# A change to a kernel

A Trainium2 kernel in raw Bass. Each change is traced through the code before it is run; then its result is given, and at the end why.

## The inputs

From the reference program:

~~~python
D_MODEL = 1024
BATCH = 1
SEQ = 256
DEPTH = 1
N_MEM = 256
D_MIX = D_MODEL
D_MLSTM = D_MIX // 2
N_MLSTM_HEADS = 4
MLSTM_HEAD_DIM = D_MLSTM // N_MLSTM_HEADS
MLSTM_CHUNK = 128
CONV_WIDTH = 5
D_GMLP = D_MIX - D_MLSTM
N_GMLP_GROUPS = 4
GMLP_GROUP_DIM = D_GMLP // N_GMLP_GROUPS
GMLP_CHUNK = 128
N_GATES = 4 * N_MLSTM_HEADS
PROJ_COLS = 4 * D_MLSTM + N_GATES + 2 * D_GMLP
N_XATTN_HEADS = 4
XATTN_HEAD_DIM = D_MODEL // N_XATTN_HEADS
N_EXPERT_GROUPS = 4
EXPERTS_PER_GROUP = 8
N_EXPERTS = N_EXPERT_GROUPS * EXPERTS_PER_GROUP
TOP_K_IN_GROUP = 2
D_EXPERT = D_MODEL // 2
MOE_BLOCK = 128
RMS_EPS = 1e-6
LN_EPS = 1e-5
NEG_INIT = -1e30
DEPTH_2 = 2
GRID_W = 64
CTX_LEN = 256
D_MIX_2 = D_MODEL
W_F = D_MIX_2 // 4
W_ATT = D_MIX_2 // 4
W_CONV = D_MIX_2 // 4
W_POOL = D_MIX_2 // 4
HEAD_DIM = 64
N_HEADS = W_ATT // HEAD_DIM
N_KV_HEADS = N_HEADS // 2
GQA = N_HEADS // N_KV_HEADS
KV_DIM = N_KV_HEADS * HEAD_DIM
ATT_SCALE = HEAD_DIM ** -0.5
ROPE_FREQS = HEAD_DIM // 4
def setup_inputs(seed=0):
    out = dict(first_inputs(seed))
    for name, value in second_inputs(seed + 1).items():
        if name != "x":
            out[name + "_2"] = value
    return out
def setup_inputs(seed=0):
    import zlib
    import numpy as np
    out = dict(_drawn_inputs(seed))
    spreads = {}
    factors = {'conv_b': 8.0,
     'ln_v_b': 4.162,
     'b_rg': 8.0,
     'b_re': 4.991,
     'ctx_2': 7.166,
     'b_mod_2': 2.791,
     'q_gain_2': 8.0,
     'k_gain_2': 8.0,
     'conv_b_2': 8.0,
     'pool_scale_2': 4.25}
    for name, (base, spread) in spreads.items():
        noise = np.random.default_rng([zlib.crc32(name.encode()), seed]).standard_normal(out[name].shape)
        drawn = base * np.exp(spread * noise) if base else spread * noise
        out[name] = __import__('jax').numpy.asarray(drawn.astype(out[name].dtype))
    for name, factor in factors.items():
        out[name] = (out[name] * factor).astype(out[name].dtype)
    return out
~~~

## The kernel

This version passes the check below. Parts that the changes do not touch are left out, as marked.

~~~python
from contextlib import ExitStack
import concourse.bass as bass
from concourse import mybir
F32 = mybir.dt.float32
I32 = mybir.dt.int32
F32R = mybir.dt.float32r
ALU = mybir.AluOpType
ACT = mybir.ActivationFunctionType
AX = mybir.AxisListType
P = 128
D = 1024
KT = D // P
S = 256
TT = S // P
NH = 4
DM = 512
NE = 32
NG = 4
EPG = NE // NG
FE = 512
C = 64
A = 2 * S
AP_ = A + C
RMS_EPS, LN_EPS = 1e-6, 1e-5
BIG = 1e30
SLOTS = 4
CW = 4096
QW = CW // 4
HD2 = 64
W2 = 256
QK_SCALE = 128.0 ** -0.5
X_SCALE = 256.0 ** -0.5
A_SCALE = 64.0 ** -0.5
# ... lines 34 to 40 left out
NORMS = ["ss1", "ss2", "ss3", "ss4", "ss5", "0ss", "1ss"]
SQ_BASE = {name: 4 * n for n, name in enumerate(NORMS)}
H_BASE = {name: 8 * n for n, name in enumerate(NORMS)}
MOD0_SPLIT, MOD1_SPLIT = 4, (1, 4)
ORDER = [(f"x{g}", "a") for g in range(4)] + [("vec1", "v"), ("ss1", "a"), ("qk0", "a"), ("qk1", "a")]
# ... lines 46 to 52 left out
def modulation_groups(L, c0, c1):
    names = []
    for c in range(c0, c1):
        names += [f"mr{L}{c}"] + ([f"mt{L}{c - 1}"] if c else [])
    return names + ([f"mt{L}5"] if c1 == 6 else [])
# ... lines 58 to 73 left out
LOOP_AT = len(ORDER)
# ... lines 75 to 77 left out
for L in range(2):
    R = 2 - L
# ... lines 80 to 102 left out
INDEX = {name: n for n, (name, _) in enumerate(ORDER)}
def drained_by(name):
    n = INDEX[name]
    who = ORDER[n][1]
    return who, sum(1 for _, w in ORDER[:n + 1] if w == who)
def first_and_second_block(nc, t):
    w_in, w_in2 = t["w_in"][0], t["w_in_2"]
    def rows(w, c0, n):
        return w[:, c0:c0 + n].rearrange("(k p) n -> p k n", p=P)
    before, after = [], []
    for i, (c0, last) in enumerate([(0, "qk1"), (512, "qk3"), (1024, "v1"), (1536, "o1"), (2576, "gv1"),
                                    (2064, "gu1")]):
# ... lines 115 to 117 left out
    def mod_chunks(L, c0, c1):
        return [(f"mod{L}{i}", [(0, rows(t["w_mod_2"][L], 512 * i, 512))], f"mr{L}{i}") for i in range(c0, c1)]
# ... lines 120 to 125 left out
    for L in range(2):
        lasts = [f"{L}qkv{2 * L + 1}", f"{L}uf0", f"{L}b1", f"{L}h1", f"{L}up{1 - L}", f"{L}zp1"]
        for i, last in enumerate(lasts):
            after.append((f"{L}in{i}", [(0, rows(w_in2[L], 512 * i, min(512, 2816 - 512 * i)))], last))
        after.append((f"{L}const", [(0, t["const2"]), (WF0, rows(t["w_fourier_2"][L], 0, W2))], f"{L}wf1"))
        if L == 0:
            after.append(("0pc", [], "0co1"))
        after += [(f"{L}px", [], f"{L}xP7"), (f"{L}pT", [], f"{L}xo1")]
        after += [(f"{L}wout{i}", [(0, rows(t["w_out_2"][L], 512 * i, 512))], f"{L}out{4 * i + 3}")
                  for i in range(2)]
    NB = len(before)
    experts = ["G0", "U0"] + [f"{m}{e - (m == 'D')}" for e in range(1, NE) for m in "GUD"] + [f"D{NE - 1}"]
    def expert_slot(m, parity):
        return {"G": (0, 3)[parity], "U": 1, "D": 2}[m]
    place = {c[0]: n % SLOTS for n, c in enumerate(before)}
    place.update({name: expert_slot(name[0], int(name[1:]) % 2) for name in experts})
    place.update({c[0]: n % SLOTS for n, c in enumerate(after)})
    count = [0] * SLOTS
    landed = {}
    for name, pieces in [c[:2] for c in before] + [(e, [0]) for e in experts] + [c[:2] for c in after]:
        count[place[name]] += 16 * len(pieces)
        landed[name] = count[place[name]]
    with ExitStack() as ctx:
        def sb(name, shape, dt=F32):
            return ctx.enter_context(nc.sbuf_tensor(name, shape, dt))
        def sem(name):
            return ctx.enter_context(nc.semaphore(name))
        ring = sb("ring", [P, SLOTS, CW])
# ... lines 154 to 158 left out
        X = sb("X", [P, 2, KT, S])
        H = sb("H", [P, 2, KT, S])
        AR = 14368
# ... lines 162 to 183 left out
        bank = [ctx.enter_context(nc.psum_tensor(f"bank{i}", [P, 512], F32)) for i in range(8)]
        eb = [bank[(i + LOOP_AT - 1) % 8] for i in range(8)]
        def slot(name, k=KT, n=512, c0=0):
            return ring[:, place[name], c0:c0 + k * n].rearrange("p (k n) -> p k n", k=k)
        ident, trf, trb = c1[:, ID0:ID0 + P], c1[:, TRF0:TRF0 + P], c1[:, TRB0:TRB0 + P]
# ... lines 189 to 191 left out
        def view(at, cols, **dims):
            v = ar[:, at:at + cols]
            names = " ".join(dims)
            last = dict(list(dims.items())[:-1])
            return v.rearrange(f"p ({names}) -> p {names}", **last) if len(dims) > 1 else v
        qkp = view(0, 2080, k=8, s=260)
        W = view(0, 2048, u=16, s=128)
# ... lines 199 to 207 left out
        E = view(12320, 2048, u=16, s=128)
        WT = E
# ... lines 210 to 259 left out
        w_loaded = [sem(f"w_loaded{i}") for i in range(SLOTS)]
        psum_full = sem("psum_full")
        a_drained = sem("a_drained")
        v_drained = sem("v_drained")
# ... lines 264 to 293 left out
        XE, GF, UF, TH, AC, AF, AT, YF, YB, TF, YS = range(11)
        slow = [sem(f"slow_{n}") for n in ("window", "gate", "up", "tanh", "act", "act_turned", "actT",
                                           "down", "y", "y_turned", "yT")]
        chain_s = sem("chain_s")
        s_loaded = sem("s_loaded")
        def v1(a, k=0):
            return vT[:, a + k:a + k + 1]
        def v2(a, k=0):
            return vT[:, NV1 + a + k:NV1 + a + k + 1]
        def attention_room(L):
            pc = ring[:, place["0pc"], :]
            return (pc[:, 0:2048].rearrange("p (t h m) -> p t h m", t=2, h=4),
                    pc[:, 2048:4096].rearrange("p (h m s) -> p h m s", h=4, m=2),
                    ring[:, place[f"{L}px"], :].rearrange("p (t h m) -> p t h m", t=2, h=4),
                    ring[:, place[f"{L}pT"], :].rearrange("p (h m s) -> p h m s", h=4, m=4))
        def full(eng, name):
            eng.wait_ge(psum_full, INDEX[name] + 1)
            return bank[INDEX[name] % 8]
        def emptied(eng, name):
            who, n = drained_by(name)
            eng.wait_ge(a_drained if who == "a" else v_drained, n)
        def chunk_number(m, e):
            if not isinstance(e, int):
                return e * 3 + {"G": -1, "U": 0, "D": 4}[m]
            return experts.index(f"{m}{e}")
        def quarter(m, parity, q):
            return ring[:, expert_slot(m, parity), q * QW:q * QW + QW]
        def each_expert(eng, first, last, step, **kw):
            with eng.Fori(first // 2, (last + 1) // 2) as i:
                for j in range(2):
                    step(i * 2 + j, j, **kw)
        def weights(eng, name):
            eng.wait_ge(w_loaded[place[name]], landed[name])
        def tiles(a, pat):
            return a.rearrange(pat, p=P)
# ... lines 329 to 345 left out
        def everywhere(a, shape):
            return a.unsqueeze(0).broadcast_to(shape)
# ... lines 348 to 365 left out
        def _(sp):
            sp.dma_start(xin, t["x"][0].rearrange("(t p) n -> p t n", p=P)).then_inc(ld_x, 16)
            occupant = {}
            def load(name, pieces, release):
                old = occupant.get(place[name])
                if old and pieces:
                    if old[0] in experts:
                        split(int(old[0][1:]), old[0][0])
                    else:
                        sp.wait_ge(psum_full, INDEX[old[1]] + 1)
                for c0, src in pieces:
                    k, m = (src.shape[1], src.shape[2]) if len(src.shape) == 3 else (1, src.shape[1])
                    dst = ring[:, place[name], c0:c0 + k * m]
                    if len(src.shape) == 3:
                        dst = dst.rearrange("p (k n) -> p k n", k=k)
                    sp.dma_start(dst, src).then_inc(w_loaded[place[name]], 16)
                occupant[place[name]] = (name, release)
            def split(e, m):
                sp.wait_ge(lo_done[0], chunk_number(m, e) + 1)
                sp.wait_ge(lo_done[3], chunk_number(m, e) + 1)
            wsrc = {"G": t["w_gate"][0], "U": t["w_up"][0], "D": t["w_down"][0]}
            def expert(m, e):
                return wsrc[m][bass.ds(e, 1)].rearrange("a (k p) n -> p (a k) n", p=P)
            load(*before[0])
            sp.wait_ge(ld_vec1, 16 * len(vec1_loads))
            sp.dma_start(memin, t["mem"][0].rearrange("(t p) n -> p t n", p=P)).then_inc(ld_mem, 16)
            load(*before[1])
            sp.dma_start(ctxin, t["ctx_2"][0].rearrange("(t p) n -> p t n", p=P)).then_inc(ld_ctx, 16)
            sp.wait_ge(ld_vec2, 16 * len(vec2_loads))
            for name, pieces, release in before[2:]:
                load(name, pieces, release)
            for name in experts[:5]:
                load(name, [(0, expert(name[0], int(name[1:])))], None)
            def load_step(e, parity):
                for m, f, par in (("G", e, parity), ("U", e, parity), ("D", e - 1, 1 - parity)):
                    split(f - (2 if m == "G" else 1), m)
                    k = 4 if m == "D" else 8
                    at_ = expert_slot(m, par)
                    sp.dma_start(ring[:, at_, :].rearrange("p (k n) -> p k n", k=k), expert(m, f))\
                        .then_inc(w_loaded[at_], 16)
            each_expert(sp, 2, NE - 1, load_step)
            for name in (f"G{NE - 2}", f"G{NE - 1}", f"U{NE - 1}", f"D{NE - 2}"):
                occupant[place[name]] = (name, None)
            load(experts[-1], [(0, expert("D", NE - 1))], None)
            load(*after[0])
            load(*after[1])
            sp.wait_ge(win_ready, 2)
            rows_max = sp.value_load(mxc[0:1, 0:1], min_val=0, max_val=S)
            with sp.If(rows_max > C):
                sp.wait_ge(ys_ready, NE)
                with sp.Fori(0, NE) as e:
                    sp.wait_ge(slow[XE], e * 4 + 1)
                    for m, k in (("G", 8), ("U", 8), ("D", 4)):
                        sp.dma_start(ring[:, "GUD".index(m), :].rearrange("p (k n) -> p k n", k=k),
                                     expert(m, e)).then_inc(s_loaded, 16)
                sp.wait_ge(slow[YS], NE * 4)
            for name, pieces, release in after[2:]:
                load(name, pieces, release)
            for half in range(2):
                emptied(sp, f"fin{2 * half + 1}")
                c = slice(512 * half, 512 * half + 512)
                sp.dma_start(t["out"][0].rearrange("(t p) n -> p t n", p=P)[:, :, c], outb[:, :, c])\
                    .then_inc(stored, 16)
            sp.wait_ge(stored, 32)
        @block.gpsimd
        def _(gp):
            for dst, src in vec2_loads:
                gp.dma_start(dst, src).then_inc(ld_vec2, 16)
            gp.wait_ge(v_chain, 1)
            for dst, src in misc_loads:
                gp.dma_start(dst, src).then_inc(ld_misc, 16)
            def split_first(m, e, parity):
                gp.wait_ge(hi_done[0], chunk_number(m, e) + 1)
                gp.tensor_tensor(w_lo[:, 0, :], quarter(m, parity, 0), w_hi[:, 0, :].bitcast(F32), ALU.subtract)\
                    .then_inc(lo_done[0], 1)
            def split_step(e, parity):
                split_first("G", e, parity)
                split_first("U", e, parity)
                split_first("D", e - 1, 1 - parity)
            split_first("G", 0, 0)
            split_first("U", 0, 0)
            split_step(1, 1)
            each_expert(gp, 2, NE - 1, split_step)
            split_first("D", NE - 1, 1)
        @block.tensor
        def _(pe):
            at = [0]
            last = [None]
            def group(name):
                n = at[0]
                assert ORDER[n][0] == name, (ORDER[n][0], name)
                if n >= 8 and not LOOP_AT <= n < LOOP_AT + 8:
                    emptied(pe, ORDER[n - 8][0])
                at[0] += 1
                return bank[n % 8]
            def mm(o, lhsT, rhs, start=True, stop=True):
                last[0] = pe.matmul(o, lhsT, rhs, start=start, stop=stop)
            def turn(o, a):
                last[0] = pe.transpose(o, a, ident[0:a.shape[0], 0:a.shape[0]])
            def filled():
                last[0].then_inc(psum_full, 1)
            def turn_tokens(prefix, src):
                for g in range(4):
                    b = group(f"{prefix}{g}")
                    for k in range(2):
                        for tt in range(TT):
                            kk = 2 * g + k
                            turn(b[:, k * S + tt * P:k * S + tt * P + P], src[:, tt, kk * P:kk * P + P])
                    filled()
            def norm_sum(name, sq, streams=1):
                b = group(name)
                for k in range(KT):
                    if k % 2 == 0:
                        pe.wait_ge(sq_ready, SQ_BASE[name] + k // 2 + 1)
                    rhs = sq[:, k] if streams == 1 else sq[:, :, k]
                    o = b[:, 0:S] if streams == 1 else b[:, :].rearrange("p (r s) -> p r s", r=2)
                    mm(o, ones, rhs, k == 0, k == KT - 1)
                filled()
            def tile_ready(norm, k):
                pe.wait_ge(h_ready, H_BASE[norm] + k + 1)
            def to_channels(names, w, h, norm=None):
                for g, name in enumerate(names):
                    b = group(name)
                    for j in range(2):
                        m = 2 * g + j
                        for k in range(KT):
                            if norm and m == 0:
                                tile_ready(norm, k)
                            mm(b[:, j * S:j * S + S], w[:, k, m * P:m * P + P], h[:, k], k == 0, k == KT - 1)
                    filled()
            def to_tokens(names, w, h):
                for tt, name in enumerate(names):
                    b = group(name)
                    for k in range(KT):
                        mm(b[:, :], h[:, k, tt * P:tt * P + P], w[:, k], k == 0, k == KT - 1)
                    filled()
# ... lines 502 to 509 left out
            norm_sum("ss1", h)
            weights(pe, "in0")
            to_channels(["qk0", "qk1"], slot("in0"), h, "ss1")
            pe.wait_ge(ld_mem, 16)
            turn_tokens("mem", memin)
# ... lines 515 to 520 left out
            filled()
            weights(pe, "in1")
            to_channels(["qk2", "qk3"], slot("in1"), h)
            pe.wait_ge(ld_gates, 16 * len(gate_loads))
            pe.wait_ge(ld_misc, 16 * len(misc_loads))
# ... lines 526 to 534 left out
            for c, n in ((2, "v"), (3, "o"), (4, "gv"), (5, "gu")):
                weights(pe, f"in{c}")
                to_tokens([f"{n}0", f"{n}1"], slot(f"in{c}"), h)
            for c in range(2):
                weights(pe, f"kv{c}")
                to_channels([f"km{2 * c}", f"km{2 * c + 1}"], slot(f"kv{c}"), H[:, 1], "ss2" if c == 0 else None)
            pe.wait_ge(lf_ready, 1)
            b = group("bcum")
# ... lines 543 to 551 left out
            for c in range(2):
                weights(pe, f"kv{c + 2}")
                to_tokens([f"vm{2 * c}", f"vm{2 * c + 1}"], slot(f"kv{c + 2}"), H[:, 1])
            pe.wait_ge(dmx_ready, 1)
            b = group("mxb")
# ... lines 557 to 562 left out
            def modulation(L, c0, c1):
                def turned(c):
                    emptied(pe, f"mr{L}{c}")
                    b = group(f"mt{L}{c}")
                    for m in range(4):
                        turn(b[:, 2 * m:2 * m + 2], mrow[L][:, c % 2, m * P:m * P + P])
                    filled()
                pe.wait_ge(sc_ready, 1)
                for c in range(c0, c1):
                    weights(pe, f"mod{L}{c}")
                    w = slot(f"mod{L}{c}")
                    b = group(f"mr{L}{c}")
                    for k in range(KT):
# ... lines 576 to 649 left out
            for c in range(2):
                weights(pe, f"wout{c}")
                to_channels([f"wo{2 * c}", f"wo{2 * c + 1}"], slot(f"wout{c}"), yT)
            norm_sum("ss3", H[:, 0])
            for c in range(2):
                weights(pe, f"wq{c}")
                to_channels([f"xq{2 * c}", f"xq{2 * c + 1}"], slot(f"wq{c}"), H[:, 0],
                            "ss3" if c == 0 else None)
            emptied(pe, "xq3")
# ... lines 659 to 684 left out
            for c in range(2):
                weights(pe, f"wox{c}")
                to_channels([f"xw{2 * c}", f"xw{2 * c + 1}"], slot(f"wox{c}"), oTx)
            norm_sum("ss4", H[:, 0])
            b = group("lg")
# ... lines 690 to 733 left out
            def qkv_columns(L, r, tt, waits):
                w = slot(f"{L}in0")
                c0 = 256 if L == 1 and r == 1 else 0
                b = group(f"{L}qkv{2 * r + tt}")
                for k in range(KT):
                    if waits:
                        pe.wait_ge(h_ready, H_BASE[f"{L}ss"] + 8 * r + k + 1)
                    mm(b[:, c0:512], H[:, r, k, tt * P:tt * P + P], w[:, k, c0:512], k == 0, k == KT - 1)
                filled()
# ... lines 743 to 756 left out
            def turn_rows(src, banks, done):
                for k in range(4 * len(banks)):
                    ins = pe.transpose(banks[k // 4][:, (k % 4) * P:(k % 4) * P + P], src[:, k * P:k * P + P], ident)
                ins.then_inc(done, 1)
            def expert_step(e, parity=0, gate=True, down1=True, up1=True, y2=True, again=3):
                if gate:
                    pe.wait_ge(x_lo_ready, e + 1)
                    if up1:
                        pe.wait_ge(g_out, e)
                    project("G", e, x_hl, eb[0:1])
                if up1:
                    pe.wait_ge(u_out, e)
                    if again:
                        pe.wait_ge(u_summed, e - 1)
                    turn_rows(uS, eb[5:6], u_turned)
                if gate:
                    project("U", e, x_hl, eb[1:2])
                if y2:
                    pe.wait_ge(y_out, e - 1)
                    if again == 3:
                        pe.wait_ge(ys_ready, e - 2)
                    turn_rows(yS, eb[6:8], y_turned)
                if gate:
                    pe.wait_ge(g_out, e + 1)
                    if up1:
                        pe.wait_ge(g_summed, e)
                    turn_rows(gS, eb[4:5], g_turned)
                if down1:
                    pe.wait_ge(a_lo_ready, e)
                    project("D", e - 1, a_hl, eb[2:4])
            expert_step(0, down1=False, up1=False, y2=False)
            expert_step(1, y2=False, again=False)
            expert_step(2, again=2)
            expert_step(3)
            each_expert(pe, 4, NE - 1, expert_step)
            expert_step(NE, gate=False)
            expert_step(NE + 1, gate=False, down1=False, up1=False)
            pe.wait_ge(ctx_ready, 1)
            weights(pe, "0in0")
            qkv_columns(0, 1, 0, False)
            pe.wait_ge(win_ready, 2)
            rows_max = pe.value_load(mxc[0:1, 0:1], min_val=0, max_val=S)
            with pe.If(rows_max > C):
                def hold():
                    pe.matmul(eb[4][:, 0:1], ident, ones[:, 0:1], start=True, stop=True)
                def all_rows(bk, w, done):
                    for k in range(KT):
                        ins = pe.matmul(bk[0:C, :], sx[:, k, :], w[:, k], start=(k == 0), stop=(k == KT - 1))
                    ins.then_inc(done, 1)
                with pe.Fori(0, NE) as e:
                    for q in range(4):
                        pe.wait_ge(slow[XE], e * 4 + (q + 1))
                        if q == 0:
                            pe.wait_ge(s_loaded, e * 48 + 48)
                        all_rows(eb[0], ring[:, 0, :].rearrange("p (k n) -> p k n", k=8), slow[GF])
                        all_rows(eb[2], ring[:, 1, :].rearrange("p (k n) -> p k n", k=8), slow[UF])
                        pe.wait_ge(slow[AC], e * 4 + (q + 1))
                        hold()
                        for k in range(4):
                            ins = pe.transpose(eb[4][:, k * C:k * C + C], sac[:, k * P:k * P + P], ident[0:C, 0:C])
                        ins.then_inc(slow[AF], 1)
                        pe.wait_ge(slow[AT], e * 4 + (q + 1))
                        w = ring[:, 2, :].rearrange("p (k n) -> p k n", k=4)
                        for half in range(2):
                            for k in range(4):
                                ins = pe.matmul(eb[5 + half][0:C, :], sacT[:, k, :],
                                                w[:, k, half * 512:half * 512 + 512], start=(k == 0), stop=(k == 3))
                        ins.then_inc(slow[YF], 1)
                        pe.wait_ge(slow[YB], e * 4 + (q + 1))
                        hold()
                        for k in range(KT):
                            ins = pe.transpose(eb[7][:, k * C:k * C + C], sy[:, k * P:k * P + P], ident[0:C, 0:C])
                        ins.then_inc(slow[TF], 1)
                pe.wait_ge(slow[YS], NE * 4)
            pe.wait_ge(ys_ready, NE)
            for g in range(2):
                b = group(f"pw{g}")
                for j in range(2):
                    for tt in range(TT):
                        turn(b[:, j * S + tt * P:j * S + tt * P + P], Pw[:, tt, (2 * g + j) * P:(2 * g + j) * P + P])
                filled()
            for g in range(8):
                st, half = divmod(g, 2)
                b = group(f"yt{g}")
                for j in range(4):
                    turn(b[:, j * P:j * P + P], ys[:, 4 * half + j, st * P:st * P + P])
                filled()
            emptied(pe, "pw1")
            emptied(pe, "yt6")
            emptied(pe, "yt7")
            for g in range(4):
                b = group(f"co{g}")
                for j in range(2):
                    for a in range(4):
                        kk = 2 * g + j
                        mm(b[:, j * S:j * S + S], yk[a][:, kk * P:kk * P + P], PwT[:, a, :], a == 0, a == 3)
                filled()
            norm_sum("ss5", H[:, 0])
            def turn_result(half):
                for tt in range(TT):
                    b = group(f"fin{2 * half + tt}")
                    for j in range(4):
                        turn(b[:, j * P:j * P + P], X[:, 0, 4 * half + j, tt * P:tt * P + P])
                    filled()
            for L in range(2):
                R = 2 - L
                pc2, pcT2, px2, pT2 = attention_room(L)
                def wide(name, w, m):
                    b = group(f"{L}{name}")
                    for k in range(KT):
                        if R == 2:
                            mm(b[:, :].rearrange("p (r s) -> p r s", r=2), w[:, k, m * P:m * P + P],
                               H[:, :, k], k == 0, k == KT - 1)
                        else:
                            mm(b[:, 0:S], w[:, k, m * P:m * P + P], H[:, 0, k], k == 0, k == KT - 1)
                    filled()
                def tokens2(name, w, streams):
                    for r in streams:
                        b = group(f"{L}{name}{r}")
                        for tt in range(TT):
                            for k in range(KT):
                                mm(b[:, tt * W2:tt * W2 + W2], H[:, r, k, tt * P:tt * P + P], w[:, k, :],
                                   k == 0, k == KT - 1)
                        filled()
                if L == 1:
                    weights(pe, "1in0")
                if L == 0:
                    qkv_columns(L, 1, 1, False)
                    norm_sum("0ss", H[:, 0])
                    weights(pe, "0in1")
                    tokens2("uf", slot("0in1")[:, :, 256:512], (1,))
                    qkv_columns(L, 0, 0, True)
                    qkv_columns(L, 0, 1, False)
                else:
                    norm_sum("1ss", H, 2)
                    for r in range(2):
                        qkv_columns(L, r, 0, True)
                        qkv_columns(L, r, 1, False)
                weights(pe, f"{L}in1")
                w = slot(f"{L}in1")
                wide("za0", w, 0)
                wide("za1", w, 1)
                tokens2("uf", w[:, :, 256:512], (0,))
                weights(pe, f"{L}in2")
                w = slot(f"{L}in2")
                for i, n in enumerate(("zf0", "zf1", "b0", "b1")):
                    wide(n, w, i)
                weights(pe, f"{L}in3")
                w = slot(f"{L}in3")
                for i, n in enumerate(("c0", "c1", "h0", "h1")):
                    wide(n, w, i)
                weights(pe, f"{L}in4")
                w = slot(f"{L}in4")
                wide("zc0", w, 0)
                wide("zc1", w, 1)
                tokens2("up", w[:, :, 256:512], range(R))
                weights(pe, f"{L}in5")
                w = slot(f"{L}in5", KT, 256)
                wide("zp0", w, 0)
                wide("zp1", w, 1)
# ... lines 917 to 933 left out
                for g in range(8):
# ... lines 935 to 937 left out
                    filled()
                weights(pe, f"{L}const")
                cc = ring[:, place[f"{L}const"], :]
                dft = cc[:, DFT0:DFT0 + 1024].rearrange("p (t n) -> p t n", t=2)
# ... lines 942 to 967 left out
                def both(b):
                    return b[:, 0:R * S]
# ... lines 970 to 1016 left out
                for c in range(2):
                    weights(pe, f"{L}wout{c}")
                    w = slot(f"{L}wout{c}")
                    for m in range(4):
                        if L == 1 and 4 * c + m == 6:
# ... lines 1022 to 1032 left out
        def _(act):
            n = [0]
            def link(ins):
                n[0] += 1
                ins.then_inc(a_chain, 1)
                act.wait_ge(a_chain, n[0])
# ... lines 1039 to 1043 left out
            def take(name, dst, src=None, func=ACT.Copy, **kw):
                b = full(act, name)
                src = b[:, :] if src is None else src(b)
                act.activation(dst, src, func, **kw).then_inc(a_drained, 1)
            def flat(v):
                return v.rearrange("p a b -> p (a b)")
            def root(name, n=S):
                n_ = NORMS.index(name)
                act.activation(sm[:, 1192 + n_:1193 + n_], eps, ACT.Sqrt)
                if H_BASE[name]:
                    act.wait_ge(h_ready, H_BASE[name])
                take(name, flat(sd)[:, 0:n], lambda b: b[:, 0:n], ACT.Sqrt, scale=1.0 / D, bias=eps[:, 0:1])
            eps, eps_ln = sm[:, 1190:1191], sm[:, 1191:1192]
            def take_qk(g):
                take(f"qk{g}", qkp[:, 2 * g:2 * g + 2, 2:2 + S], lambda b: b[:, :].rearrange("p (k s) -> p k s", k=2))
# ... lines 1059 to 1097 left out
            def take_modulation(L, c0, c1):
                for name in modulation_groups(L, c0, c1):
                    c = int(name[3])
                    if name[1] == "r":
                        if c >= 2:
                            full(act, f"mt{L}{c - 2}")
                        take(name, mrow[L][:, c % 2, :], lambda b: b[0:2, :])
                    else:
                        take(name, modr[:, L, 8 * c:8 * c + 8], lambda b: b[:, 0:8])
# ... lines 1107 to 1124 left out
            def softmax_exp(names, heads, p, width, base, col):
                for g, name in enumerate(names):
                    b = full(act, name)
                    act.wait_ge(mx_ready, base + g + 1)
                    for j in range(heads):
                        tt, hh = g % TT, heads * (g // TT) + j
                        ins = act.activation(p[:, tt, hh, :], b[:, j * width:j * width + width], ACT.Exp,
                                             scale=col[2], bias=sm[:, col[0] + 4 * tt + hh:col[0] + 4 * tt + hh + 1],
                                             accum_out=sm[:, col[1] + 4 * tt + hh:col[1] + 4 * tt + hh + 1])
                        if j == heads - 1:
                            ins.then_inc(a_drained, 1)
# ... lines 1136 to 1153 left out
            def split_hi(m, e, parity, between=None):
                name = None if not isinstance(e, int) else f"{m}{e}"
                at_ = expert_slot(m, parity)
                if name:
                    weights(act, name)
                elif m == "G":
                    act.wait_ge(w_loaded[at_], landed[f"G{parity}"] + (e - parity) * 8)
# ... lines 1161 to 1172 left out
            def starts_at(e, q):
                return act.value_load(win[0:1, bass.ds(e + q * NE, 1)], min_val=0, max_val=A)
            def chunk_out(m, e, dst, banks, again, turned, out):
                act.wait_ge(used[3], chunk_number(m, e) + 1)
                if again:
                    act.wait_ge(turned, e)
                for b_, o in enumerate(banks):
                    ins = act.activation(dst[:, b_ * 512:b_ * 512 + 512], o[:, :], ACT.Copy)
                ins.then_inc(out, 1)
            def rows_hi(e):
                w0 = starts_at(e, 0)
                act.activation(x_hl[:, :, 0:C], xs[:, :, bass.ds(w0, C)], ACT.Copy).then_inc(x_hi_ready, 1)
            def scalar_step(e, parity, gate=True, one=True, two=True, more=True, again=3):
                if gate and not (isinstance(e, int) and e == 0):
                    split_hi("G", e, parity)
                if two:
                    chunk_out("D", e - 2, yS, eb[2:4], again == 3, y_turned, y_out)
                if one:
                    act.wait_ge(g_summed, e)
                    if two:
                        act.wait_ge(act_mid, e - 1)
                    act.activation(th, gT, ACT.Tanh, scale=0.5).then_inc(tanh_ready, 1)
                if gate:
                    split_hi("U", e, parity)
                    chunk_out("G", e, gS, eb[0:1], one, g_turned, g_out)
                def act_hi():
                    act.wait_ge(act_ready, e)
                    if two:
                        act.wait_ge(used[3], chunk_number("D", e - 2) + 1)
                    act.activation(a_hl[:, :, 0:C], aT, ACT.Copy).then_inc(a_hi_ready, 1)
                if one:
                    split_hi("D", e - 1, 1 - parity, act_hi)
                if gate:
                    if more:
                        act.wait_ge(used[3], chunk_number("U", e) + 1)
                        rows_hi(e + 1)
                    chunk_out("U", e, uS, eb[1:2], one, u_turned, u_out)
            emptied(act, "xs7")
            rows_hi(0)
            scalar_step(0, 0, one=False, two=False)
            scalar_step(1, 1, two=False)
            scalar_step(2, 0, again=2)
            scalar_step(3, 1)
            each_expert(act, 4, NE - 3, scalar_step)
            scalar_step(NE - 2, 0)
            scalar_step(NE - 1, 1, more=False)
            scalar_step(NE, 0, gate=False)
            scalar_step(NE + 1, 1, gate=False, one=False)
            rows_max = act.value_load(mxc[0:1, 0:1], min_val=0, max_val=S)
            with act.If(rows_max > C):
                act.wait_ge(ys_ready, NE)
                with act.Fori(0, NE) as e:
                    for q in range(4):
                        w0 = starts_at(e, q)
                        act.activation(sx, xs[:, :, bass.ds(w0, C)], ACT.Copy).then_inc(slow[XE], 1)
                        act.wait_ge(slow[GF], e * 4 + (q + 1))
                        act.activation(sth, eb[0][0:C, :], ACT.Tanh, scale=0.5).then_inc(slow[TH], 1)
                        act.wait_ge(slow[AF], e * 4 + (q + 1))
                        act.activation(sacT.rearrange("p k c -> p (k c)"), eb[4][:, 0:4 * C],
                                       ACT.Copy).then_inc(slow[AT], 1)
                        act.wait_ge(slow[TF], e * 4 + (q + 1))
                        act.activation(ys[:, :, bass.ds(w0, C)], eb[7][:, :].rearrange("p (k c) -> p k c", k=KT),
                                       ACT.Copy).then_inc(slow[YS], 1)
                        act.wait_ge(slow[YS], e * 4 + (q + 1))
            def take_qkv(L, tt):
                c0 = 256 if L == 1 and tt >= 2 else 0
                take(f"{L}qkv{tt}", qkv[:, tt, c0:512], lambda b: b[:, c0:512])
            take_qkv(0, 2)
            for g in range(2):
                take(f"pw{g}", flat(PwT[:, 2 * g:2 * g + 2]))
            for g in range(1, 8, 2):
                st, half = divmod(g, 2)
                if g == 1:
                    act.wait_ge(ys_ready, NE)
                take(f"yt{g}", yk[st][:, half * 512:half * 512 + 512])
            root("ss5")
            for L in range(2):
                R = 2 - L
                def half(b):
                    return b[:, 0:R * S]
                def two(v):
                    return v.rearrange("p r s -> p (r s)")
                pc2, pcT2, px2, pT2 = attention_room(L)
                if L == 0:
                    take_qkv(L, 3)
                    root("0ss")
                    take("0uf1", flat(uf[:, 2:4]))
                    take_qkv(L, 0)
                    take_qkv(L, 1)
# ... lines 1262 to 1305 left out
        def _(dve):
            n = [0]
            def link(ins):
                n[0] += 1
                ins.then_inc(v_chain, 1)
                dve.wait_ge(v_chain, n[0])
            def tail(ins, s):
                tails[id(s)] = tails.get(id(s), 0) + 1
                ins.then_inc(s, 1)
                dve.wait_ge(s, tails[id(s)])
            tails = {}
            def taken(ins):
                taken_n[0] += 1
                ins.then_inc(v_drained, 1)
                dve.wait_ge(v_drained, taken_n[0])
            taken_n = [0]
            def over(v, shape, axis):
                return v.unsqueeze(axis).broadcast_to(shape)
            def tt_(o, a, b, op):
                return dve.tensor_tensor(o, a, b, op)
            def ts_(o, a, s1, s2=None, op0=ALU.mult, op1=None):
                if s2 is None:
                    return dve.tensor_scalar(o, a, s1, None, op0)
                return dve.tensor_scalar(o, a, s1, s2, op0, op1)
            def stt(o, a, s, b, op0, op1):
                return dve.scalar_tensor_tensor(out=o, in0=a, scalar=s, in1=b, op0=op0, op1=op1)
# ... lines 1332 to 1337 left out
            def squares(src, dst):
                tt_(dst, src, src, ALU.mult).then_inc(sq_ready, 1)
            def inverse_root(name, n=S):
                emptied(dve, name)
                link(dve.reciprocal(rs[:, :, :].rearrange("p r s -> p (r s)")[:, 0:n],
                                    sd[:, :, :].rearrange("p r s -> p (r s)")[:, 0:n]))
            def norm(name, src, dst, gain):
                inverse_root(name)
                for k in range(KT):
                    stt(dst[:, k], src[:, k], gain(k), rs[:, 0, :], ALU.mult, ALU.mult).then_inc(h_ready, 1)
                dve.wait_ge(h_ready, H_BASE[name] + KT)
            def modulation(L):
                emptied(dve, f"mt{L}5")
                o = V_BMOD + NV1 + 24 * L
                link(tt_(mod[:, L], modr[:, L].rearrange("p (m r) -> p m r", r=2),
                         over(vT[:, o:o + 24], [P, 24, 2], 2), ALU.add))
                o = V_NG + NV1 + 8 * L
                link(stt(gsc[:, L], mod[:, L, 8:16], 1.0, over(vT[:, o:o + 8], [P, 8, 2], 2), ALU.add, ALU.mult))
            def modulated_norm(L, r, ready):
                first = n[0]
                for k in range(KT + 1):
                    if k < KT:
                        n[0] += 1
                        stt(H[:, r, k], X[:, r, k], gsc[:, L, k, r:r + 1], rs[:, r], ALU.mult, ALU.mult)\
                            .then_inc(v_chain, 1)
                    if k:
                        dve.wait_ge(v_chain, first + k)
                        ins = ts_(H[:, r, k - 1], H[:, r, k - 1], mod[:, L, k - 1, r:r + 1], None, ALU.add)
                        if ready is h_ready or k == KT:
                            ins.then_inc(ready, 1)
# ... lines 1368 to 1385 left out
            def u16(a):
                return sm[:, a:a + 16].rearrange("p (d t h) -> p d t h", d=2, t=2)
# ... lines 1388 to 1504 left out
            def residual(prefix):
                for g in range(4):
                    b = full(dve, f"{prefix}{g}")
                    v = X[:, 0, 2 * g:2 * g + 2].rearrange("p k s -> p (k s)")
                    taken(tt_(v, v, b[:, :], ALU.add))
                    squares(X[:, 0, 2 * g:2 * g + 2], H[:, 0, 2 * g:2 * g + 2])
# ... lines 1511 to 1513 left out
                def columns(c, g):
                    c += 4 * (g % TT) + heads * (g // TT)
                    return sm[:, c:c + heads]
# ... lines 1517 to 1536 left out
            def first_max(vals, w, mx, one):
                s = scr[:, :, 0:w]
                link(dve.tensor_reduce(mx, vals, AX.X, ALU.max))
                link(tt_(s, vals, over(mx, [P, 2, w], 2), ALU.is_equal))
                link(ts_(s, s, -64.0, 64.0, ALU.mult, ALU.add))
                link(tt_(s, s, over(iota[:, 0:w], [P, 2, w], 1), ALU.add))
                link(dve.tensor_reduce(sm[:, 570:572], s, AX.X, ALU.min))
                link(tt_(one, over(iota[:, 0:w], [P, 2, w], 1), over(sm[:, 570:572], [P, 2, w], 2), ALU.is_equal))
# ... lines 1545 to 1595 left out
            def split_lo(m, e, parity, between=None):
                for q in range(1, 4):
                    if between and q == 2:
                        between()
                    dve.wait_ge(hi_done[q], chunk_number(m, e) + 1)
                    tt_(w_lo[:, q, :], quarter(m, parity, q), w_hi[:, q, :].bitcast(F32), ALU.subtract)\
                        .then_inc(lo_done[q], 1)
# ... lines 1603 to 1614 left out
            def starts_at(e):
                return dve.value_load(win[0:1, bass.ds(e, 1)], min_val=0, max_val=A)
            def rows_lo(e):
                w0 = starts_at(e)
                dve.wait_ge(x_hi_ready, e + 1)
                tt_(x_hl[:, :, C:2 * C], xs[:, :, bass.ds(w0, C)], x_hl[:, :, 0:C].bitcast(F32), ALU.subtract)\
                    .then_inc(x_lo_ready, 1)
            def both(b):
                v = b[:, :].rearrange("p (k h c) -> p k h c", k=4, h=2)
                return v[:, :, 0, :], v[:, :, 1, :]
            def vector_step(e, parity, gate=True, one=True, two=True, more=True):
                if gate and not (isinstance(e, int) and e == 0):
                    split_lo("G", e, parity)
                if one:
                    dve.wait_ge(tanh_ready, e)
                    stt(th, th, 1.0, gT, ALU.add, ALU.mult).then_inc(act_mid, 1)
                if gate:
                    split_lo("U", e, parity)
                if one:
                    dve.wait_ge(u_turned, e)
                    dve.tensor_copy(uT, both(eb[5])[0]).then_inc(chain_u, 1)
                    dve.wait_ge(chain_u, e)
                    tt_(uT, uT, both(eb[5])[1], ALU.add).then_inc(u_summed, 1)
                    dve.wait_ge(u_summed, e)
                    if two:
                        dve.wait_ge(a_lo_ready, e - 1)
                    stt(aT, th, 0.5, uT, ALU.mult, ALU.mult).then_inc(act_ready, 1)
                    def act_lo():
                        dve.wait_ge(a_hi_ready, e)
                        tt_(a_hl[:, :, C:2 * C], aT, a_hl[:, :, 0:C].bitcast(F32), ALU.subtract)\
                            .then_inc(a_lo_ready, 1)
                    split_lo("D", e - 1, 1 - parity, act_lo)
                if gate:
                    if more:
                        rows_lo(e + 1)
                    dve.wait_ge(g_turned, e + 1)
                    dve.tensor_copy(gT, both(eb[4])[0]).then_inc(chain_g, 1)
                    dve.wait_ge(chain_g, e + 1)
                    tt_(gT, gT, both(eb[4])[1], ALU.add).then_inc(g_summed, 1)
                if two:
                    w0 = starts_at(e - 2)
                    dve.wait_ge(y_turned, e - 1)
                    for b_ in range(2):
                        hi, lo = both(eb[6 + b_])
                        o = ys[:, 4 * b_:4 * b_ + 4, bass.ds(w0, C)]
                        dve.tensor_copy(y_sum[:, 4 * b_:4 * b_ + 4], hi).then_inc(chain_y, 1)
                        dve.wait_ge(chain_y, (e - 2) * 2 + (b_ + 1))
                        ins = tt_(o, y_sum[:, 4 * b_:4 * b_ + 4], lo, ALU.add)
                    ins.then_inc(ys_ready, 1)
            rows_lo(0)
            vector_step(0, 0, one=False, two=False)
            vector_step(1, 1, two=False)
            each_expert(dve, 2, NE - 3, vector_step)
            vector_step(NE - 2, 0)
            vector_step(NE - 1, 1, more=False)
            vector_step(NE, 0, gate=False)
            vector_step(NE + 1, 1, gate=False, one=False)
            rows_max = dve.value_load(mxc[0:1, 0:1], min_val=0, max_val=S)
            with dve.If(rows_max > C):
                with dve.Fori(0, NE) as e:
                    for q in range(4):
                        dve.wait_ge(slow[TH], e * 4 + (q + 1))
                        dve.wait_ge(slow[UF], e * 4 + (q + 1))
                        stt(sth, sth, 1.0, eb[0][0:C, :], ALU.add, ALU.mult).then_inc(chain_s, 1)
                        dve.wait_ge(chain_s, e * 4 + (q + 1))
                        stt(sac, sth, 0.5, eb[2][0:C, :], ALU.mult, ALU.mult).then_inc(slow[AC], 1)
                        dve.wait_ge(slow[YF], e * 4 + (q + 1))
                        dve.tensor_copy(sy[:, 0:512], eb[5][0:C, :])
                        dve.tensor_copy(sy[:, 512:1024], eb[6][0:C, :]).then_inc(slow[YB], 1)
            for g in range(0, 8, 2):
                st, half = divmod(g, 2)
                b = full(dve, f"yt{g}")
                taken(dve.tensor_copy(yk[st][:, half * 512:half * 512 + 512], b[:, :]))
            residual("co")
            norm("ss5", X[:, 0], X[:, 0], lambda k: v1(V_GFIN, k))
            for g in range(4):
                squares(X[:, 0, 2 * g:2 * g + 2], H[:, 0, 2 * g:2 * g + 2])
            for L in range(2):
                R = 2 - L
                pc2, pcT2, px2, pT2 = attention_room(L)
                def two(v):
                    return v.rearrange("p r s -> p (r s)")
                inverse_root(f"{L}ss", (1 + L) * S)
                modulated_norm(L, 0, h_ready)
                if L == 1:
                    modulated_norm(L, 1, h_ready)
                emptied(dve, f"{L}qkv{2 * L + 1}")
                qsq = view(11296, 1536, t=4, n=384)
                def heads(v, t0, t1, h0_, h1_):
                    return v[:, t0:t1, h0_ * HD2:h1_ * HD2].rearrange("p t (h e) -> p t h e", e=HD2)
                parts = [(0, 4, 0, 6)] if L == 0 else [(0, 2, 0, 6), (2, 4, 4, 6)]
                for a0, a1, b0, b1 in parts:
                    link(tt_(heads(qsq, a0, a1, b0, b1), heads(qkv, a0, a1, b0, b1),
                             heads(qkv, a0, a1, b0, b1), ALU.mult))
                ssq = sm[:, 600:624].rearrange("p (t h) -> p t h", t=4)
                link(dve.memset(sm[:, 600:624], 1.0))
                for n_, (a0, a1, b0, b1) in enumerate(parts):
                    ins = dve.tensor_reduce(ssq[:, a0:a1, b0:b1], heads(qsq, a0, a1, b0, b1), AX.X, ALU.add)
# ... lines 1713 to 1716 left out
                for a0, a1, b0, b1 in parts:
                    for ta in range(a0, a1):
# ... lines 1719 to 1721 left out
                        link(ins)
                weights(dve, f"{L}const")
                rope = ring[:, place[f"{L}const"], ROPE0:ROPE0 + 128].rearrange("p (t c a f) -> p t c a f", t=2, c=2, a=2)
                for tt in range(TT):
                    v = qkv[:, tt, 0:384].rearrange("p (h a w f) -> p h a w f", h=6, a=2, w=2)
                    for a in range(2):
# ... lines 1728 to 1730 left out
                        T = [sm[:, 500 + 96 * 0:596], sm[:, 1000:1096], sm[:, 792:888], sm[:, 392:488]]
                        T = [x.rearrange("p (h f) -> p h f", h=6) for x in T]
# ... lines 1733 to 1747 left out
                    def cw2(w):
                        return v2(V_CW2, (L * 3 + w) * 2 + i)
# ... lines 1750 to 1797 left out
    def by_tile(m):
        return m.reshape(TT, P, -1).transpose(1, 0, 2).reshape(P, -1)
# ... lines 1800 to 1818 left out
_INS = ['x', 'mem', 'g_mix', 'w_in', 'conv_w', 'conv_b', 'gate_b', 'g_head', 'ln_v_g', 'ln_v_b', 'w_s', 'b_s',
# ... lines 1820 to 1823 left out
def kernel(**inputs):
# ... lines 1825 to 1831 left out
    for name, a in [(n, inputs[n]) for n in _INS] + [("const1", one), ("const2", two)]:
        a = _np.ascontiguousarray(a)
        arrays[f"in_{name}_dram"] = a
        tensors[name] = nc.dram_tensor(f"in_{name}_dram", a.shape, _mybir.dt.from_np(a.dtype),
                                       kind="ExternalInput").ap()
    tensors["out"] = nc.dram_tensor("out_0_dram", (1, S, D), F32, kind="ExternalOutput").ap()
# ... lines 1838 to 1841 left out
~~~

## The check

Each version is built for the chip and then run in the instruction-level simulator with its race detector on. The run must end, and the outputs must be finite and agree with the reference within bounds. A version can fail by a data race, a semaphore race, a deadlock, NaN or inf, wrong values, a read of memory that it has not written, or a refusal by the build. The simulator fills memory that was never written with NaN and refuses most reads of bytes that still belong to an earlier tile.

## Change 1, to the kernel above

~~~diff
--- before.py
+++ after.py
@@ -411,7 +411,7 @@
             load(*after[1])
             sp.wait_ge(win_ready, 2)
             rows_max = sp.value_load(mxc[0:1, 0:1], min_val=0, max_val=S)
-            with sp.If(rows_max > C):
+            with sp.If(rows_max > 8):
                 sp.wait_ge(ys_ready, NE)
                 with sp.Fori(0, NE) as e:
                     sp.wait_ge(slow[XE], e * 4 + 1)
@@ -796,7 +796,7 @@
             qkv_columns(0, 1, 0, False)
             pe.wait_ge(win_ready, 2)
             rows_max = pe.value_load(mxc[0:1, 0:1], min_val=0, max_val=S)
-            with pe.If(rows_max > C):
+            with pe.If(rows_max > 8):
                 def hold():
                     pe.matmul(eb[4][:, 0:1], ident, ones[:, 0:1], start=True, stop=True)
                 def all_rows(bk, w, done):
@@ -1219,7 +1219,7 @@
             scalar_step(NE, 0, gate=False)
             scalar_step(NE + 1, 1, gate=False, one=False)
             rows_max = act.value_load(mxc[0:1, 0:1], min_val=0, max_val=S)
-            with act.If(rows_max > C):
+            with act.If(rows_max > 8):
                 act.wait_ge(ys_ready, NE)
                 with act.Fori(0, NE) as e:
                     for q in range(4):
@@ -1670,7 +1670,7 @@
             vector_step(NE, 0, gate=False)
             vector_step(NE + 1, 1, gate=False, one=False)
             rows_max = dve.value_load(mxc[0:1, 0:1], min_val=0, max_val=S)
-            with dve.If(rows_max > C):
+            with dve.If(rows_max > 8):
                 with dve.Fori(0, NE) as e:
                     for q in range(4):
                         dve.wait_ge(slow[TH], e * 4 + (q + 1))
~~~

### Trace

1. The diff, hunk by hunk.
 - Sync queue: `sp.If(rows_max > C)` becomes `> 8`. The block waits on `ys_ready` and `slow[XE]`, writes ring slots 0, 1, 2 by DMA, increments `s_loaded`, and waits on `slow[YS]`.
 - Tensor queue: same threshold. The block uses `eb[0]`, `eb[2]`, `eb[4]` to `eb[7]`, ring slots 0 to 2, `sx`, `sac`, `sacT`, `sy` and the `slow` semaphores.
 - Scalar queue: same threshold. The block writes `sx`, `sth`, `sacT`, `ys`.
 - Vector queue: same threshold. The block writes `sth`, `sac`, `sy` and increments `chain_s`.

2. Is the branch taken? C is 64. With 256 tokens and `TOP_K_IN_GROUP = 2` there are 512 assignments (`A = 2 * S`) over 32 experts, a mean of 16. By pigeonhole the largest count is at least 16, above 8. The filling of `mxc` is left out, but its name and `max_val=S` fit a per-expert maximum. All four engines read the same `mxc` cell, so they branch alike and the block now runs.

3. Semaphore counts. At e=0, q=0 the scalar queue raises `slow[XE]` to 1. The sync queue then issues three DMAs, `s_loaded` reaches 48, and the tensor queue waits for 0*48+48 = 48. GF=1, TH=1, AC=1, AF=1, AT=1, YF=1, YB=1, TF=1 and YS=1 follow in turn. At e=16 XE must reach 65 and `s_loaded` 816. At e=31, q=3 YS is 128 = NE*4. The next expert's DMA needs `XE >= e*4+1`, which follows YS of the previous expert, so slot 2 is not overwritten under its reader. No cycle appears here.

4. PSUM. `eb[i] = bank[(i + LOOP_AT - 1) % 8]`. The group `0qkv2`, the first after the loop, sits in bank LOOP_AT % 8, which is `eb[1]`. The block leaves `eb[1]` and `eb[3]` alone, so that pending result survives. `eb[6]` and `eb[7]` are last read by the vector queue before `ys_ready` reaches 32, which the scalar queue awaits before `sx`. That closes the banks.

5. `sy` is written by two copies, and only the second increments `slow[YB]`. The Trainium skill's PSUM page gives VectorE's queue as strict FIFO, and the increment sits on the later copy; `chunk_out` has the same shape on ScalarE. Nothing decisive here.

6. Ring slots. What do slots 0 and 1 hold when the block starts? `place.update({c[0]: n % SLOTS for n, c in enumerate(after)})` puts `after[0]` in slot 0 and `after[1]` in slot 1. Both are loaded by `load(*after[0])` and `load(*after[1])` before the sync `If`. The tensor queue executes `weights(pe, "0in0")` before its own `If`, so `0in0` must be one of the two, else the queues would stall. The printed loop that builds `after` starts with `0in0`, then `0in1`.

7. The block's DMA writes `ring[:, "GUD".index(m), :]`, so G goes to slot 0 and U to slot 1. Its guards are `sp.wait_ge(ys_ready, NE)` and `sp.wait_ge(slow[XE], 1)`. `ys_ready` comes from the vector queue after the last `y_turned`. `slow[XE]` comes from the scalar queue. Both follow the tensor queue's last `turn_rows`, which precedes `qkv_columns(0, 1, 0, False)` in that queue. The eight matmuls of that call read `slot("0in0")`, and their `psum_full` increment is awaited by neither guard. So the read of slot 0 and the DMA write over it are unordered.

8. A second pair: the `after[1]` load into slot 1 and the U DMA into slot 1 come from one queue, with no wait on `w_loaded[1]` between them. The DMA page of the Trainium skill says the same queue does not order two transfers; only the completion semaphore does.

9. Even with lucky timing, after the block `qkv_columns(L, 1, 1, False)` reads `slot("0in0")` again, and `weights(pe, "0in1")` is met by the old count. Nothing reloads either, so expert 31's gate and up weights would be multiplied in: finite but wrong values.

10. Ranking. The slot 0 write against the tensor reads is met at e=0, before the damaged weights are used. The overwrite is certain; the missing ordering holds on every schedule. The forecast is a data race, with wrong values behind it should the race go unreported.

Verdict before the run: it fails with a data race (chance of passing: 4 in 100).

### Result

The version failed with a data race.

~~~text
RaceCondition: Single-core race (core 0)
WRITE(ring) without proper synchronization with prior op READ(ring) which is PE instruction #2936, but this WRITE is only synchronized with PE instructions through #2935. The current op is SDMA packets on HWDGE queue of SP (qSPDynamicHW) engines 0,1,2,3,4,5,6,7,8,9,10,11,12,13,14,15 (#129 on engine 0).
Prior Instruction I-2043 :  PE Matmult wait:S[w_loaded0]>=384 out=[dt.float32@bank7_set:[[512, 128], [1, 512]]] in=[dt.float32@ring_set:[[16384, 128], [1, 512]], dt.float32@H_set+2048:[[4096, 128], [1, 128]]] start_tensor_calc=True stop_tensor_calc=False tile_size=(128, 128) tile_position=(0, 0) 
Current Instruction I-215 :  SP DMACopy out=[dt.float32@ring_set:[[16384, 128], [512, 8], [1, 512]], R64[SP_bcreg0_lo:SP_bcreg0_hi]] in=[dt.float32@in_w_gate_dram_set:R[SP_tmp_213][[512, 128], [65536, 8], [1, 512]], R64[SP_bcreg0_lo:SP_bcreg0_hi]] queue=qSPDynamicHW mode=Copy oob_is_err=True cce_op=AluOpType.bypass single_packet=False ant_dge_precooked=True  update:S[s_loaded]+=16
~~~

## Trying a fix

Step 7 found this fault. I-215 is the SP load of `w_gate` into slot 0; I-2043 is the `0in0` matmul into bank7, PE instruction #2936, while the guards reach only #2935. Moving the `after` loads and their first reader behind the block also cures steps 8 and 9.

~~~diff
--- before.py
+++ after.py
@@ -408,6 +408,4 @@
                 occupant[place[name]] = (name, None)
             load(experts[-1], [(0, expert("D", NE - 1))], None)
-            load(*after[0])
-            load(*after[1])
             sp.wait_ge(win_ready, 2)
             rows_max = sp.value_load(mxc[0:1, 0:1], min_val=0, max_val=S)
@@ -420,5 +418,5 @@
                                      expert(m, e)).then_inc(s_loaded, 16)
                 sp.wait_ge(slow[YS], NE * 4)
-            for name, pieces, release in after[2:]:
+            for name, pieces, release in after:
                 load(name, pieces, release)
             for half in range(2):
@@ -793,6 +791,4 @@
             expert_step(NE + 1, gate=False, down1=False, up1=False)
             pe.wait_ge(ctx_ready, 1)
-            weights(pe, "0in0")
-            qkv_columns(0, 1, 0, False)
             pe.wait_ge(win_ready, 2)
             rows_max = pe.value_load(mxc[0:1, 0:1], min_val=0, max_val=S)
@@ -829,4 +825,6 @@
                         ins.then_inc(slow[TF], 1)
                 pe.wait_ge(slow[YS], NE * 4)
+            weights(pe, "0in0")
+            qkv_columns(0, 1, 0, False)
             pe.wait_ge(ys_ready, NE)
             for g in range(2):
~~~

The block now owns slots 0 to 2 until `slow[YS]` reaches 128, and only then do the `after` loads refill them. Both queues moved together, so no wait on `0in0` precedes its load, and the group order and `landed` counts stay. The remaining risk is a second fault in the block, which the first hid: `sx`, `sac` or `sy` may likely share bytes with live data in left-out lines. The printed handshakes close, so passing is more probable. Chance of passing: 77 in 100.

The patched version passed the check.

The pass confirms the cure: the block runs at the new threshold and the outputs agree, on the simulator only; the patched version was not run on a chip. The feared overlap of `sx`, `sac` or `sy` with live data was a guess at left-out lines, and no fault of that kind showed. The patch puts the two loads and the first projection after the block instead of before it. No run tested either half alone.

## Why change 1 failed

The deciding rule, from the code and the message, is that a write over a buffer that another engine reads needs a wait that covers its last reader, and that a later reader needs the contents loaded after that write. The kernel before the change has the same unguarded block and passed, so the block was likely skipped there, its largest count not above 64; nothing else protected slot 0.

By the code, a chip would compute wrong values too: without a reload after the block, later reads of `0in0` and `0in1` find expert weights.

The trace in hindsight. The forecast before the run was right, and step 7 decided it; it holds. The recounts hold: `slow[XE]` 65 and `s_loaded` 816 at e=16, and YS 128 at the end.

Step 2 rested on the left-out filling of `mxc`, and step 6 on the printed building of `after`. The message bears out what the case needs of both: the block's DMA ran, and the matmul read slot 0 under `w_loaded0`.

Step 8's unordered slot 1 writes and step 9's lost weights were not reported. The patched version loads `0in0` and `0in1` after the block, so it has neither.

To carry over. When a change makes a formerly skipped branch run, list what each buffer it overwrites holds at that point. Check that its guards cover the last reader and the last load, and that later readers get the contents back.
